# Gate matmuls of the linear recurrence moved to split F32R passes, with the gate weights, the norm-scale buffer and the start of the attention phase rearranged

A Trainium2 kernel in raw Bass, reviewed for correctness before it was run.

## The reference

~~~python
import jax, jax.numpy as jnp
from jax import lax
import numpy as np
D_MODEL = 1024
BATCH = 1
SEQ = 1024
DEPTH = 1
CHUNK = 64
PLE_DIM = 256
EPS = 1e-6
LRU_WIDTH = D_MODEL // 2
LRU_BLOCKS = 8
LRU_BLOCK = LRU_WIDTH // LRU_BLOCKS
CONV_WIDTH = 4
LRU_C = 8.0
N_Q_HEADS = 8
N_KV_HEADS = 2
HEAD_DIM = 64
Q_GROUP = N_Q_HEADS // N_KV_HEADS
WINDOW = 128
WINDOW_CHUNKS = WINDOW // CHUNK
ATTN_WIDTH = N_Q_HEADS * HEAD_DIM
KV_WIDTH = N_KV_HEADS * HEAD_DIM
MIX_WIDTH = LRU_WIDTH + ATTN_WIDTH
IN_WIDTH = 2 * LRU_WIDTH + ATTN_WIDTH + 2 * KV_WIDTH
D_FF = 4 * D_MODEL
NEG_INF = -1e30
kernel_name = "hymba_rglru_swa_sink_alibi_block"
def rmsnorm(x, g):
    xf = x.astype(jnp.float32)
    y = xf * lax.rsqrt(jnp.mean(xf * xf, axis=-1, keepdims=True) + EPS)
    return (y * g.astype(jnp.float32)).astype(x.dtype)
def causal_depthwise_conv(x, w, b):
    s = x.shape[1]
    xp = jnp.pad(x, ((0, 0), (CONV_WIDTH - 1, 0), (0, 0)))
    out = b
    for k in range(CONV_WIDTH):
        out = out + xp[:, k:k + s] * w[k]
    return out
def _lin_rec_combine(e1, e2):
    a1, b1 = e1
    a2, b2 = e2
    return a1 * a2, a2 * b1 + b2
def rg_lru(x, w_a, b_a, w_i, b_i, lam):
    bsz, s, _ = x.shape
    xb = x.reshape(bsz, s, LRU_BLOCKS, LRU_BLOCK)
    r = jax.nn.sigmoid((jnp.einsum('bsnc,ncd->bsnd', xb, w_a).reshape(bsz, s, LRU_WIDTH) + b_a).astype(jnp.float32))
    ig = jax.nn.sigmoid((jnp.einsum('bsnc,ncd->bsnd', xb, w_i).reshape(bsz, s, LRU_WIDTH) + b_i).astype(jnp.float32))
    log_a = LRU_C * r * jax.nn.log_sigmoid(lam.astype(jnp.float32))
    a = jnp.exp(log_a)
    mult = jnp.sqrt(-jnp.expm1(2.0 * log_a))
    bterm = mult * (ig * x.astype(jnp.float32))
    _, h = lax.associative_scan(_lin_rec_combine, (a, bterm), axis=1)
    return h.astype(x.dtype)
def alibi_slopes(n_heads):
    return jnp.power(2.0, -8.0 * jnp.arange(1, n_heads + 1, dtype=jnp.float32) / n_heads)
def chunk_window_attention(q, k, v, sinks):
    bsz, s = q.shape[:2]
    nc = s // CHUNK
    pad = (WINDOW_CHUNKS - 1) * CHUNK
    kw = WINDOW_CHUNKS * CHUNK
    qc = q.reshape(bsz, nc, CHUNK, N_KV_HEADS, Q_GROUP, HEAD_DIM)
    kp = jnp.pad(k, ((0, 0), (pad, 0), (0, 0), (0, 0))).reshape(bsz, nc + WINDOW_CHUNKS - 1, CHUNK, N_KV_HEADS, HEAD_DIM)
    vp = jnp.pad(v, ((0, 0), (pad, 0), (0, 0), (0, 0))).reshape(bsz, nc + WINDOW_CHUNKS - 1, CHUNK, N_KV_HEADS, HEAD_DIM)
    kb = jnp.concatenate([kp[:, w:w + nc] for w in range(WINDOW_CHUNKS)], axis=2)
    vb = jnp.concatenate([vp[:, w:w + nc] for w in range(WINDOW_CHUNKS)], axis=2)
    scores = jnp.einsum('bcqhgd,bckhd->bhgcqk', qc, kb,
                        preferred_element_type=jnp.float32) * (HEAD_DIM ** -0.5)
    qi = jnp.arange(CHUNK)
    kj = jnp.arange(kw)
    dist = jnp.abs(pad + qi[:, None] - kj[None, :]).astype(jnp.float32)
    slopes = alibi_slopes(N_Q_HEADS).reshape(N_KV_HEADS, Q_GROUP)
    bias = -slopes[:, :, None, None, None] * dist[None, None, None]
    key_pos = jnp.arange(nc)[:, None] * CHUNK - pad + kj[None, :]
    valid = (key_pos >= 0)[None, None, None, :, None, :]
    scores = jnp.where(valid, scores + bias[None], NEG_INF)
    sink = jnp.broadcast_to(sinks.astype(jnp.float32).reshape(1, N_KV_HEADS, Q_GROUP, 1, 1, 1),
                            scores.shape[:-1] + (1,))
    probs = jax.nn.softmax(jnp.concatenate([scores, sink], axis=-1), axis=-1)[..., :kw]
    out = jnp.einsum('bhgcqk,bckhd->bcqhgd', probs.astype(v.dtype), vb)
    return out.reshape(bsz, s, ATTN_WIDTH)
def setup_inputs(seed: int = 0) -> dict:
    key = jax.random.key(seed)
    ks = jax.random.split(key, 24)
    f32 = jnp.float32
    def nrm(k, shape, scale):
        return jax.random.normal(k, shape, f32) * scale
    def gain(k, shape):
        return 1.0 + 0.05 * jax.random.normal(k, shape, f32)
    a0 = jax.random.uniform(ks[10], (DEPTH, LRU_WIDTH), f32, 0.9, 0.999)
    base = a0 ** (1.0 / LRU_C)
    lam = jnp.log(base) - jnp.log1p(-base)
    return {
        "x": nrm(ks[0], (BATCH, SEQ, D_MODEL), 1.0),
        "p": nrm(ks[1], (DEPTH, BATCH, SEQ, PLE_DIM), 1.0),
        "g_mix": gain(ks[2], (DEPTH, D_MODEL)),
        "w_in": nrm(ks[3], (DEPTH, D_MODEL, IN_WIDTH), D_MODEL ** -0.5),
        "w_conv": nrm(ks[4], (DEPTH, CONV_WIDTH, LRU_WIDTH), CONV_WIDTH ** -0.5),
        "b_conv": nrm(ks[5], (DEPTH, LRU_WIDTH), 0.02),
        "w_lru_a": nrm(ks[6], (DEPTH, LRU_BLOCKS, LRU_BLOCK, LRU_BLOCK), LRU_BLOCK ** -0.5),
        "b_lru_a": nrm(ks[7], (DEPTH, LRU_WIDTH), 0.02),
        "w_lru_i": nrm(ks[8], (DEPTH, LRU_BLOCKS, LRU_BLOCK, LRU_BLOCK), LRU_BLOCK ** -0.5),
        "b_lru_i": nrm(ks[9], (DEPTH, LRU_WIDTH), 0.02),
        "lru_lambda": lam,
        "sinks": nrm(ks[11], (DEPTH, N_Q_HEADS), 0.5),
        "g_lru_out": gain(ks[12], (DEPTH, LRU_WIDTH)),
        "g_attn_out": gain(ks[13], (DEPTH, ATTN_WIDTH)),
        "w_out": nrm(ks[14], (DEPTH, MIX_WIDTH, D_MODEL), MIX_WIDTH ** -0.5),
        "g_ffn": gain(ks[15], (DEPTH, D_MODEL)),
        "w_ff1": nrm(ks[16], (DEPTH, D_MODEL, D_FF), D_MODEL ** -0.5),
        "w_ff2": nrm(ks[17], (DEPTH, D_FF, D_MODEL), D_FF ** -0.5),
        "g_ple": gain(ks[18], (DEPTH, D_MODEL)),
        "w_ple_gate": nrm(ks[19], (DEPTH, D_MODEL, D_MODEL), D_MODEL ** -0.5),
        "w_ple_proj": nrm(ks[20], (DEPTH, PLE_DIM, D_MODEL), PLE_DIM ** -0.5),
        "g_final": gain(ks[21], (D_MODEL,)),
    }
def reference(x, p, g_mix, w_in, w_conv, b_conv, w_lru_a, b_lru_a, w_lru_i, b_lru_i,
              lru_lambda, sinks, g_lru_out, g_attn_out, w_out, g_ffn, w_ff1, w_ff2,
              g_ple, w_ple_gate, w_ple_proj, g_final):
    bsz, s, _ = x.shape
    o1 = LRU_WIDTH
    o2 = 2 * LRU_WIDTH
    o3 = o2 + ATTN_WIDTH
    o4 = o3 + KV_WIDTH
    for i in range(DEPTH):
        h = rmsnorm(x, g_mix[i])
        z = h @ w_in[i]
        lx, lg = z[..., :o1], z[..., o1:o2]
        q = z[..., o2:o3].reshape(bsz, s, N_Q_HEADS, HEAD_DIM)
        k = z[..., o3:o4].reshape(bsz, s, N_KV_HEADS, HEAD_DIM)
        v = z[..., o4:].reshape(bsz, s, N_KV_HEADS, HEAD_DIM)
        lx = causal_depthwise_conv(lx, w_conv[i], b_conv[i])
        y_lru = rg_lru(lx, w_lru_a[i], b_lru_a[i], w_lru_i[i], b_lru_i[i], lru_lambda[i])
        y_lru = rmsnorm(y_lru * jax.nn.gelu(lg), g_lru_out[i])
        y_att = rmsnorm(chunk_window_attention(q, k, v, sinks[i]), g_attn_out[i])
        x = x + jnp.concatenate([y_lru, y_att], axis=-1) @ w_out[i]
        h = rmsnorm(x, g_ffn[i])
        x = x + jnp.square(jax.nn.relu(h @ w_ff1[i])) @ w_ff2[i]
        gate = jax.nn.sigmoid(rmsnorm(x, g_ple[i]) @ w_ple_gate[i])
        x = x + gate * (p[i] @ w_ple_proj[i])
    return rmsnorm(x, g_final)
_drawn_inputs = setup_inputs
def setup_inputs(seed=0):
    import zlib
    import numpy as np
    out = dict(_drawn_inputs(seed))
    spreads = {}
    factors = {'b_lru_a': 21.369, 'b_lru_i': 8.0, 'g_ple': 25.929}
    for name, (base, spread) in spreads.items():
        noise = np.random.default_rng([zlib.crc32(name.encode()), seed]).standard_normal(out[name].shape)
        drawn = base * np.exp(spread * noise) if base else spread * noise
        out[name] = __import__('jax').numpy.asarray(drawn.astype(out[name].dtype))
    for name, factor in factors.items():
        out[name] = (out[name] * factor).astype(out[name].dtype)
    return out
~~~

## The kernel before

This version passed the check below.

Parts that the change does not touch are left out, as marked.

~~~python
from contextlib import ExitStack
import numpy as np
import concourse.bass as bass
from concourse import mybir
F32 = mybir.dt.float32
F32R = mybir.dt.float32r
ALU = mybir.AluOpType
ACT = mybir.ActivationFunctionType
AX = mybir.AxisListType
P = 128
SEQ = 1024
D = 1024
KD = D // P
HALF = SEQ // 2
LRU = D // 2
LT = LRU // P
ATT = D // 2
HD = 64
NQ, NKV = 8, 2
CHUNK = 64
KVW = NKV * HD
IN_W = 2 * LRU + ATT + 2 * KVW
FF = 4 * D
PLE = 256
EPS = 1e-6
NEG_INF = -1e30
UNITS = SEQ // (2 * CHUNK)
PAD = CHUNK
PIECE = 2048
HP = PIECE // 2
QP = HP // 2
STAGES = 4
IN_PIECES = IN_W // 256
OUT_PIECES = 4
FF_BLOCK = 256
FF_BLOCKS = FF // FF_BLOCK
GATE_PIECES = D // 256
PARTS = ((0, HALF), (HALF, HALF // 2), (HALF + HALF // 2, HALF // 2))
LAST = len(PARTS) - 1
FF_FIRST = IN_PIECES + OUT_PIECES
GATE_FIRST = FF_FIRST + 2 * FF_BLOCKS
IN_GROUPS = 4 * IN_PIECES
L_GROUPS = 16
A_GROUPS = 16
L0 = IN_GROUPS
A0 = L0 + L_GROUPS
MAIN_GROUPS = A0 + A_GROUPS
IN_BANKS = 4
OUT_BANKS = 3
A_BANKS = (1, 2, 0, 3)
GATE_AT = [5, 9, 13, 17]
H_MIX, H_LRU, H_ATT, H_FFN, H_PLE = 0, 16, 24, 32, 48
SS_MIX, SS_LRU, SS_ATT, SS_FFN, SS_PLE, SS_FIN = 0, 2, 4, 6, 8, 10
SQ_TILES = [8, 8, 4, 4, 4, 4, 8, 8, 8, 8] + [KD] * len(PARTS)
SQ_BY = [sum(SQ_TILES[:n + 1]) for n in range(len(SQ_TILES))]
RING = 2
POOL_OUT, DVE_OUT = (6, 7), (0, 1, 2, 3, 4, 5)
OUT_AT = {14: ((0, 0), (1, 0)), 15: ((2, 0), (3, 0)), 16: ((4, 0),), 17: ((5, 0),), 18: ((6, 0),), 19: ((7, 0),),
          21: ((0, 1), (1, 1)), 22: ((2, 1), (3, 1), (4, 1)), 23: ((5, 1), (6, 1), (7, 1))}
LAST_STORES = (slice(0, 1), slice(1, 3), slice(6, 8), slice(3, 5), slice(5, 6))
RING_FREE = 2
VEC = {}
# ... lines 63 to 66 left out
NVEC = sum(v.stop - v.start for v in VEC.values())
def build(nc, x, p, vectors, gates_w, w_in, w_out, w_ff1, w_ff2, w_ple_gate, w_ple_proj, alibi, out):
    ctx = ExitStack()
    with ctx:
        KB = 1024
        base = -(-(nc.sbuf_base) // 32) * 32
        def at(name, offset, shape, dt=F32):
            return nc.alloc_sbuf_tensor_at(name, shape, dt, offset=base + offset)
        def sem(name):
            return ctx.enter_context(nc.semaphore(name))
        XT, HH, HL, WH, WL, ST = 0, 32 * KB, 64 * KB, 96 * KB, 112 * KB, 128 * KB
        T, Y, G, Q = 144 * KB, 160 * KB, 176 * KB, 192 * KB
        KV = 208 * KB
        xT = at("xT", XT, [P, KD, SEQ])
        h_hi = at("h_hi", HH, [P, KD, SEQ], F32R)
        h_lo = at("h_lo", HL, [P, KD, SEQ], F32R)
        w_hi = at("w_hi", WH, [P, 2, PIECE], F32R)
        w_lo = at("w_lo", WL, [P, 2, PIECE], F32R)
        stage = at("stage", ST, [P, STAGES, HP])
        gate_w = at("gate_w", Q, [P, 2, LT, P])
        sq = at("sq", T, [P, RING, HALF])
        acc = at("acc", T + 4 * KB, [P, SEQ])
        lru_r = at("lru_r", T, [P, SEQ])
        lru_i = at("lru_i", T + 4 * KB, [P, SEQ])
        lru_u = at("lru_u", T + 8 * KB, [P, SEQ])
        lru_x = at("lru_x", T + 12 * KB, [P, SEQ])
        yl = at("yl", Y, [P, LT, SEQ])
        gl = at("gl", G, [P, LT, SEQ])
        r_lru = at("r_lru", G + 12 * KB, [P, SEQ])
        qT = at("qT", Q, [P, SEQ // CHUNK, LT, CHUNK])
        kT = at("kT", KV, [P, PAD + SEQ])
        vT = at("vT", KV + 4 * (PAD + SEQ), [P, PAD + SEQ])
        v_win = at("v_win", T + 8 * KB, [P, SEQ // CHUNK, P])
        prob = at("prob", G, [P, 2, 1024])
        probT = at("probT", G + 8 * KB, [P, 1024])
        bias = at("bias", G + 12 * KB, [P, 512])
        scaled = at("scaled", T + 8 * KB, [P, 2, HALF])
        r_ffn = at("r_ffn", KV, [P, SEQ])
        u_hi = at("u_hi", Y, [P, 2, SEQ], F32R)
        u_lo = at("u_lo", Y + 8 * KB, [P, 2, SEQ], F32R)
        relu = at("relu", G, [P, 2, HALF])
        usq = at("usq", G + 4 * KB, [P, 2, HALF])
        pT = at("pT", G + 8 * KB, [P, 2, SEQ])
        pT_hi = at("pT_hi", T, [P, 2, SEQ], F32R)
        pT_lo = at("pT_lo", T + 8 * KB, [P, 2, SEQ], F32R)
        pw_hi = at("pw_hi", Q, [P, PIECE], F32R)
        pw_lo = at("pw_lo", Q + 8 * KB, [P, PIECE], F32R)
        gt = at("gt", G, [P, 2, HALF])
        r_fin = at("r_fin", KV, [P, SEQ])
        sq2 = at("sq2", G + 4 * KB, [P, RING, HALF])
        acc2 = at("acc2", KV + 4 * (PAD + SEQ), [P, SEQ])
        o_ring = at("o_ring", Y, [P, KD, HALF])
        at_byte = KV + 2 * 4 * (PAD + SEQ)
        small = {}
        for name, shape in (("r_mix", [P, SEQ]), ("ident", [P, P]), ("ones", [P, P]), ("vec", [P, NVEC]),
                            ("nsink", [P, 8]), ("eps", [P, 1]),
                            ("lam", [P, 6, LT]), ("nmax", [P, 2, 8]), ("smax", [P, 2, 8]),
                            ("esink", [P, 2, 8]), ("den", [P, 2, 8])):
            small[name] = at(name, at_byte, shape)
            at_byte += -(-4 * int(np.prod(shape[1:])) // 32) * 32
        r_mix, ident, ones, vec = (small[n] for n in ("r_mix", "ident", "ones", "vec"))
        nsink, eps, lam = (small[n] for n in ("nsink", "eps", "lam"))
        nmax, smax, esink, den = (small[n] for n in ("nmax", "smax", "esink", "den"))
        (v_mix, v_conv, v_bconv, v_ba, v_bi, v_lam, v_lru, v_att, v_ffn, v_ple, v_fin, sink) = (
            vec[:, VEC[n]] for n in VEC)
        c_tanh, c_exp = lam[:, 4, :], lam[:, 5, :]
        bank = [ctx.enter_context(nc.psum_tensor(f"bank{i}", [P, HALF], F32)) for i in range(8)]
        x_in = [sem(f"x_in{i}") for i in range(8)]
        stage_in = [sem(f"stage_in{i}") for i in range(STAGES)]
        vec_in, gatew_in, bias_in, p_in = sem("vec_in"), sem("gatew_in"), sem("bias_in"), sem("p_in")
        first_w_in, first_x_in, last_done = sem("first_w_in"), sem("first_x_in"), sem("last_done")
        first_high, first_low = sem("first_high"), sem("first_low")
        out_ready = [sem(f"out_ready{k}") for k in range(KD)]
        out_done = [sem(f"out_done{pair}") for pair in range(KD // 2)]
        consts, w_split, sq_used, p_ready, pool_chain = (
            sem(n) for n in ("consts", "w_split", "sq_used", "p_ready", "pool_chain"))
        main_done, gates_done, ss_done, vt_done, s_done, pt_done, o_done, ff1_done, ff2_done, gate_done, ple_done = (
            sem(n) for n in ("main_done", "gates_done", "ss_done", "vt_done", "s_done", "pt_done", "o_done",
                             "ff1_done", "ff2_done", "gate_done", "ple_done"))
        w_high, h_high, sq_done, rms_done, lam_exp, gates_sig, lru_tanh, lru_exp, lru_root = (
            sem(n) for n in ("w_high", "h_high", "sq_done", "rms_done", "lam_exp", "gates_sig", "lru_tanh",
                             "lru_exp", "lru_root"))
        gelu_done, vt_read, exp_done, pt0_read, u_high, pp_high, gate_sig, x_scaled = (
            sem(n) for n in ("gelu_done", "vt_read", "exp_done", "pt0_read", "u_high", "pp_high", "gate_sig",
                             "x_scaled"))
        dve_chain, lam_abs, lam_ready, h_ready, main_free, conv_done, lru_m2, state_done = (
            sem(n) for n in ("dve_chain", "lam_abs", "lam_ready", "h_ready", "main_free", "conv_done", "lru_m2",
                             "state_done"))
        y_done, y_normed, s_read, max_done, den_done, pt1_read, o_read, pads_ready = (
            sem(n) for n in ("y_done", "y_normed", "s_read", "max_done", "den_done", "pt1_read", "o_read",
                             "pads_ready"))
        relu_done, u_sq, u_ready, y_added, pp_ready, gate_scaled, x_gated, fin_ready = (
            sem(n) for n in ("relu_done", "u_sq", "u_ready", "y_added", "pp_ready", "gate_scaled", "x_gated",
                             "fin_ready"))
        def half(hf):
# ... lines 162 to 210 left out
        def _(sp):
            def load_x(i):
                hf, k = i // 4, 2 * (i % 4)
                sp.dma_start(xT[:, k:k + 2, half(hf)], x.rearrange("(k p) t -> p k t", p=P)[:, k:k + 2, half(hf)]
                             ).then_inc(x_in[i], 16)
            def load_half(s, src):
                if s >= STAGES:
                    sp.wait_ge(w_split, s - STAGES + 1)
                sp.dma_start(stage[:, s % STAGES, :], src).then_inc(stage_in[s % STAGES], 16)
            def load_piece(n, w, i):
                for h in range(2):
                    load_half(2 * n + h, w[i, h])
            sp.dma_start(stage[:, 0, 0:QP], w_in[0, 0, :, 0:QP]).then_inc(first_w_in, 16)
            sp.dma_start(vec[:, :], vectors).then_inc(vec_in, 16)
            sp.dma_start(xT[:, 0, half(0)], x[0:P, half(0)]).then_inc(first_x_in, 16)
            sp.dma_start(stage[:, 0, QP:HP], w_in[0, 0, :, QP:HP]).then_inc(stage_in[0], 16)
            sp.dma_start(xT[:, 1, half(0)], x[P:2 * P, half(0)]).then_inc(x_in[0], 16)
            load_x(1)
            load_half(1, w_in[0, 1])
            load_x(2)
            for i in range(3, 8):
                load_x(i)
            for n in range(1, IN_PIECES):
                load_piece(n, w_in, n)
                if n == 1:
                    sp.dma_start(gate_w[:, :, :, :], gates_w).then_inc(gatew_in, 16)
            load_piece(IN_PIECES, w_out, 0)
            sp.wait_ge(y_normed, LT)
            sp.dma_start(bias[:, :], alibi).then_inc(bias_in, 16)
            for i in range(1, OUT_PIECES):
                load_piece(IN_PIECES + i, w_out, i)
            with sp.Fori(0, FF_BLOCKS) as b:
                for i in range(4):
                    s0 = 2 * FF_FIRST + i
                    sp.wait_ge(w_split, 4 * b + (s0 - STAGES + 1))
                    sp.dma_start(stage[:, s0 % STAGES, :], (w_ff1 if i < 2 else w_ff2)[b, i % 2]
                                 ).then_inc(stage_in[s0 % STAGES], 16)
            for i in range(1 + GATE_PIECES * len(PARTS)):
                if i == 1:
                    load_piece(GATE_FIRST + i, w_ple_proj, 0)
                else:
                    load_piece(GATE_FIRST + i, w_ple_gate, (0 if i == 0 else i - 1) % GATE_PIECES)
            out_tiles = out.rearrange("(k p) t -> p k t", p=P)
            for part in range(LAST):
                for pair in range(KD // 2):
                    k = 2 * pair
                    sp.wait_ge(out_ready[k], part + 1)
                    sp.wait_ge(out_ready[k + 1], part + 1)
                    sp.dma_start(out_tiles[:, k:k + 2, tokens(part)], result(slice(k, k + 2), part)
                                 ).then_inc(out_done[pair], 16)
            for run in LAST_STORES:
                for k in range(run.start, run.stop):
                    sp.wait_ge(out_ready[k], LAST + 1)
                sp.dma_start(out_tiles[:, run, tokens(LAST)], result(run, LAST)).then_inc(last_done, 16)
            for pair in range(KD // 2):
                sp.wait_ge(out_done[pair], 16 * LAST)
            sp.wait_ge(last_done, 16 * len(LAST_STORES))
        @block.gpsimd
        def _(pool):
            pool.memset(ident[:, :], 0.0).then_inc(pool_chain, 1)
            pool.memset(ones[:, :], 1.0).then_inc(consts, 1)
            pool.memset(eps[:, :], EPS).then_inc(consts, 1)
            pool.wait_ge(pool_chain, 1)
            pool.affine_select(out=ident[:, :], in_=ident[:, :], compare_op=ALU.not_equal, fill=1.0,
                               base=0, pattern=[[-1, P]], channel_multiplier=1).then_inc(consts, 1)
            def low(s, dst=None):
                n = s // 2
                pool.wait_ge(w_high, s + 1)
                o = (s % 2) * HP
                lo, hi = (w_lo[:, slot(n), o:o + HP], w_hi[:, slot(n), o:o + HP]) if dst is None else dst
                pool.tensor_tensor(lo, stage[:, s % STAGES, :], hi, ALU.subtract).then_inc(w_split, 1)
            def sums(n, ring, total):
                for i in range(SQ_TILES[n]):
                    add_square(pool, n, i, ring, total)
            def probs(u):
                pool.wait_ge(den_done, u + 1)
                e = prob[:, u % 2, :].rearrange("p (b k) -> p b k", k=P)
                pool.tensor_tensor(e, e, den[:, u % 2, :].unsqueeze(2).to_broadcast([P, 8, P]),
                                   ALU.mult).then_inc(p_ready, 1)
            pool.wait_ge(w_split, 1)
            low(1)
            for i in range(2, KD):
                add_square(pool, SS_MIX + 1, i, sq, acc)
            for n in range(2, IN_PIECES):
                low(2 * n)
                low(2 * n + 1)
                if n == 5:
                    sums(SS_LRU, sq, acc)
                    sums(SS_LRU + 1, sq, acc)
            low(2 * 7)
            low(2 * 7 + 1)
            probs(0)
            probs(1)
            low(2 * 8)
            low(2 * 8 + 1)
            for p_ in range(8):
                if p_ == 4:
                    low(2 * 9)
                    low(2 * 9 + 1)
                if p_ + 2 < UNITS:
                    probs(p_ + 2)
            low(2 * 10)
# ... lines 313 to 316 left out
            sums(SS_FFN + 1, sq, acc)
            with pool.Fori(0, FF_BLOCKS) as b:
                for i in range(4):
                    s0 = 2 * FF_FIRST + 2 + i
                    n0, o = s0 // 2, (s0 % 2) * HP
                    pool.wait_ge(w_high, 4 * b + (s0 + 1))
                    pool.tensor_tensor(w_lo[:, n0 % 2, o:o + HP], stage[:, s0 % STAGES, :],
                                       w_hi[:, n0 % 2, o:o + HP], ALU.subtract).then_inc(w_split, 1)
            sums(SS_PLE, sq2, acc2)
            s0 = 2 * (GATE_FIRST + 1)
# ... lines 327 to 338 left out
            add_square(pool, SS_FIN + LAST, KD - 2, sq2, acc2)
            pool.wait_ge(x_scaled, KD)
            pool.wait_ge(fin_ready, 1)
            for k in POOL_OUT:
                pool.wait_ge(out_done[k // 2], 16)
                pool.tensor_tensor(result(k, LAST), xT[:, k, tokens(LAST)], r_fin[:, tokens(LAST)], ALU.mult
                                   ).then_inc(out_ready[k], 1)
        @block.tensor
        def _(pe):
            def passes(o, whi, wlo, hh, hl, first, last):
                pe.matmul(o, whi, hh, start=first, stop=False)
                pe.matmul(o, whi, hl, start=False, stop=False)
# ... lines 351 to 371 left out
            def first_groups(hf):
                g = 2 * hf
                for k in range(KD):
# ... lines 375 to 378 left out
                    pe.wait_ge(h_ready, H_MIX + 8 * hf + k + 1)
                    for m in range(2):
                        c = k * 256 + m * P
                        last = passes(bank[g + m][:, :], w_hi[:, 0, c:c + P], w_lo[:, 0, c:c + P],
                                      h_hi[:, k, half(hf)], h_lo[:, k, half(hf)], k == 0, k == KD - 1)
                        if k == KD - 1:
                            last.then_inc(main_done, 1)
            def sum_rows(n, total, b):
                pe.wait_ge(sq_used, SQ_BY[n])
                if n >= 1:
                    pe.wait_ge(rms_done, n)
                tok, width = span(n)
                pe.matmul(bank[b][:, 0:width], ones[:, :], total[:, tok], start=True, stop=True
                          ).then_inc(ss_done, 1)
            def gates(j):
                pe.wait_ge(gatew_in, 16)
                pe.wait_ge(conv_done, j + 1)
                for hf in range(2):
                    for i in range(2):
                        b = 4 + 2 * hf + i
                        if j >= 1:
                            pe.wait_ge(gates_sig, 4 * (j - 1) + 2 * hf + i + 1)
                        else:
                            pe.wait_ge(rms_done, SS_MIX + 2)
                        pe.matmul(bank[b][:, :], gate_w[:, i, j, :], lru_x[:, half(hf)], start=True, stop=True
                                  ).then_inc(gates_done, 1)
            def turn_v(i):
                pe.wait_ge(main_free, 4 * 4 + 4)
                pe.wait_ge(pads_ready, 2)
                if i >= 2:
                    pe.wait_ge(vt_read, i - 1)
                else:
                    pe.wait_ge(gates_sig, 16)
                for c in range(4 * i, 4 * i + 4):
                    last = pe.transpose(bank[6 + i % 2][:, (c % 4) * P:(c % 4 + 1) * P],
                                        vT[:, c * CHUNK:c * CHUNK + P], ident[:, :])
                last.then_inc(vt_done, 1)
            def scores(u):
                pe.wait_ge(main_free, IN_GROUPS - (0 if u >= UNITS // 2 else 2))
                for g in range(NKV):
                    if u >= 1:
                        pe.wait_ge(s_read, 2 * (u - 1) + g + 1)
                    else:
                        pe.wait_ge(rms_done, SS_LRU + 2)
                    r = slice(g * HD, (g + 1) * HD)
                    for cp in range(2):
                        c = 2 * u + cp
                        for a in range(2):
                            last = pe.matmul(bank[4 + g][:, (2 * cp + a) * P:(2 * cp + a + 1) * P],
                                             qT[r, c, 2 * a:2 * a + 2, :].rearrange("p a q -> p (a q)"),
                                             kT[r, c * CHUNK:c * CHUNK + P], start=True, stop=True)
# ... lines 430 to 583 left out
        def _(act):
            def high(s, dst=None):
# ... lines 586 to 588 left out
                hi = w_hi[:, slot(n), o:o + HP] if dst is None else dst
                act.activation(hi, stage[:, s % STAGES, :], ACT.Copy).then_inc(w_high, 1)
            def stage_count(s):
                return 16 * (s // STAGES + 1)
            def split_high(i, src, scale, k, hf):
# ... lines 594 to 596 left out
                if scale is None:
                    act.activation(dst, src, ACT.Copy).then_inc(h_high, 1)
                else:
                    act.activation(dst, src, ACT.Copy, scale=scale).then_inc(h_high, 1)
            def square(q, ring, src):
                if q >= RING:
# ... lines 603 to 614 left out
            act.wait_ge(first_w_in, 16)
            act.activation(w_hi[:, 0, 0:QP], stage[:, 0, 0:QP], ACT.Copy).then_inc(first_high, 1)
            act.wait_ge(vec_in, 16)
            act.wait_ge(first_x_in, 16)
            for hf in range(2):
                for k in range(KD):
                    if (k % 2 == 0) if hf or k > 1 else (k == 1):
                        act.wait_ge(x_in[4 * hf + k // 2], 16)
                    split_high(H_MIX + KD * hf + k, xT[:, k, half(hf)], v_mix[:, k:k + 1], k, hf)
                    square(KD * hf + k, sq, xT[:, k, half(hf)])
                    if hf == 0 and k == 0:
                        act.wait_ge(stage_in[0], 16)
                        act.activation(w_hi[:, 0, QP:HP], stage[:, 0, QP:HP], ACT.Copy).then_inc(w_high, 1)
                    if hf == 0 and k == 2:
                        high(1)
                    if hf == 1 and k == 3:
                        root(SS_MIX, 7, r_mix, D)
            root(SS_MIX + 1, 7, r_mix, D)
            act.wait_ge(w_high, 4)
            act.wait_ge(lam_abs, 1)
            act.activation(lam[:, 1, :], lam[:, 0, :], ACT.Exp, scale=-1.0).then_inc(lam_exp, 1)
            def lru_gates(j):
                if j >= 1:
                    act.wait_ge(state_done, j)
                for hf in range(2):
                    for i, (dst, bv) in enumerate(((lru_r, v_ba), (lru_i, v_bi))):
                        act.wait_ge(gates_done, 4 * j + 2 * hf + i + 1)
                        act.activation(dst[:, half(hf)], bank[4 + 2 * hf + i][:, :], ACT.Sigmoid,
                                       bias=bv[:, j:j + 1]).then_inc(gates_sig, 1)
                act.wait_ge(lam_ready, 1)
                act.wait_ge(gates_sig, 4 * j + 4)
                act.activation(lru_u[:, :], lru_r[:, :], ACT.Tanh, scale=c_tanh[:, j:j + 1]).then_inc(lru_tanh, 1)
                act.wait_ge(lru_tanh, j + 1)
                act.activation(lru_r[:, :], lru_r[:, :], ACT.Exp, scale=c_exp[:, j:j + 1]).then_inc(lru_exp, 1)
            for g in range(IN_GROUPS):
                P_, r = g // 4, g % 4
                if r == 0 and P_ >= 1:
                    n = P_ + 1
                    piece_free(act, n - 2)
                    high(2 * n)
                    high(2 * n + 1)
                if g in GATE_AT:
                    lru_gates(GATE_AT.index(g))
                if g - 1 in GATE_AT:
                    j = GATE_AT.index(g - 1)
                    act.wait_ge(lru_m2, j + 1)
                    act.activation(lru_u[:, :], lru_u[:, :], ACT.Sqrt).then_inc(lru_root, 1)
                if g in (15, 18):
                    for j in (2 * (g == 18), 2 * (g == 18) + 1):
                        act.wait_ge(main_free, 12 if g == 15 else 16)
                        act.activation(gl[:, j, :], gl[:, j, :], ACT.Gelu_apprx_tanh).then_inc(gelu_done, 1)
                if g in (20, 21):
                    hf = g - 20
                    act.wait_ge(state_done, LT)
                    for j in range(LT):
                        act.wait_ge(y_done, j + 1)
                        square(SQ_BY[SS_LRU + hf] - 4 + j, sq, yl[:, j, half(hf)])
                if g in (22, 23):
                    root(SS_LRU + g - 22, 5, r_lru, LRU)
                if 21 <= g < 25:
                    i = g - 21
                    act.wait_ge(vt_done, i + 1)
                    act.wait_ge(state_done, LT)
                    act.activation(v_win[:, 4 * i:4 * i + 4, :], bank[6 + i % 2][:, :].rearrange(
                        "p (c d) -> p c d", d=P), ACT.Copy).then_inc(vt_read, 1)
            def exps(u):
                act.wait_ge(max_done, u + 1)
                for i in range(8):
                    e = prob[:, u % 2, i * P:(i + 1) * P]
                    act.activation(e, e, ACT.Exp, bias=nmax[:, u % 2, i:i + 1],
                                   accum_out=den[:, u % 2, i:i + 1]).then_inc(exp_done, 1)
                act.activation(esink[:, u % 2, :], smax[:, u % 2, :], ACT.Exp).then_inc(exp_done, 1)
            def lru_high(hf):
                act.wait_ge(main_done, IN_GROUPS - 2 + 2 * hf)
                for j in range(LT):
                    act.wait_ge(y_normed, 4 * hf + j + 1)
                    split_high(H_LRU + 4 * hf + j, yl[:, j, half(hf)], None, j, hf)
            lru_high(0)
            exps(0)
            exps(1)
            lru_high(1)
            piece_free(act, 6)
            high(2 * 8)
            high(2 * 8 + 1)
            for u in range(UNITS):
                act.wait_ge(pt_done, 2 * u + 1)
                if u >= 1:
                    act.wait_ge(o_done, u)
                act.activation(probT[:, 0:512], bank[6][:, :], ACT.Copy).then_inc(pt0_read, 1)
                if u == 4:
                    piece_free(act, 7)
                    high(2 * 9)
                    high(2 * 9 + 1)
                if u + 2 < UNITS:
                    exps(u + 2)
                if u in (5, 6):
# ... lines 711 to 751 left out
            def ff_high(b, i):
                s0 = 2 * FF_FIRST + 2 + i
                n0, o = s0 // 2, (s0 % 2) * HP
                act.wait_ge(stage_in[s0 % STAGES], 16 * b + stage_count(s0))
                act.activation(w_hi[:, n0 % 2, o:o + HP], stage[:, s0 % STAGES, :], ACT.Copy).then_inc(w_high, 1)
            def ff_block(b, first):
                act.wait_ge(y_added, 16 * b + 4)
# ... lines 759 to 770 left out
            for i in range(4):
                k, hf = i % 2, i // 2
                act.activation(pT_hi[:, k, half(hf)], pT[:, k, half(hf)], ACT.Copy).then_inc(pp_high, 1)
            with act.Fori(1, FF_BLOCKS) as b:
                ff_block(b, False)
# ... lines 776 to 800 left out
            def final_scale(k):
                act.wait_ge(sq_done, SQ_BY[SS_FIN + LAST - 1] + k + 1)
                x_k = xT[:, k, tokens(LAST)]
                act.activation(x_k, x_k, ACT.Copy, scale=v_fin[:, k:k + 1]).then_inc(x_scaled, 1)
            for q in range(len(PARTS) * KD):
                sigmoid(q)
# ... lines 807 to 822 left out
        def _(dve):
# ... lines 824 to 828 left out
            def split_low(i, src, scale, k, hf):
# ... lines 830 to 833 left out
                if scale is None:
                    dve.tensor_tensor(o, src, hi, ALU.subtract).then_inc(h_ready, 1)
                else:
                    dve.scalar_tensor_tensor(out=o, in0=src, scalar=scale, in1=hi, op0=ALU.mult,
                                             op1=ALU.subtract).then_inc(h_ready, 1)
            def invert(n, dst):
                dve.wait_ge(rms_done, n + 1)
                link(dve.reciprocal(dst[:, span(n)[0]], dst[:, span(n)[0]]))
# ... lines 842 to 873 left out
            def conv(j):
# ... lines 875 to 879 left out
                for s in (1, 2, 3):
# ... lines 881 to 886 left out
                    else:
                        ins.then_inc(conv_done, 1)
            def decays(j):
                dve.wait_ge(lru_exp, j + 1)
# ... lines 891 to 895 left out
                dve.tensor_scalar(lru_u[:, :], lru_u[:, :], 1e-34, None, ALU.max).then_inc(lru_m2, 1)
                dve.wait_ge(conv_done, j + 1)
                link(dve.tensor_tensor(lru_x[:, :], lru_i[:, :], lru_x[:, :], ALU.mult))
            def states(j):
                dve.wait_ge(lru_root, j + 1)
                link(dve.tensor_tensor(lru_x[:, :], lru_x[:, :], lru_u[:, :], ALU.mult))
                dve.tensor_tensor_scan(yl[:, j, :], lru_r[:, :], lru_x[:, :], 0.0, ALU.mult, ALU.add
                                       ).then_inc(state_done, 1)
            dve.memset(kT[:, 0:PAD], 0.0).then_inc(pads_ready, 1)
            dve.memset(vT[:, 0:PAD], 0.0).then_inc(pads_ready, 1)
            dve.wait_ge(first_high, 1)
            dve.tensor_tensor(w_lo[:, 0, 0:QP], stage[:, 0, 0:QP], w_hi[:, 0, 0:QP], ALU.subtract
# ... lines 908 to 919 left out
            for k in range(KD):
# ... lines 921 to 923 left out
                if k in (2, 3):
# ... lines 925 to 929 left out
                    dve.wait_ge(w_high, k + 1)
                    dve.tensor_tensor(w_k[1], stage[:, k, :], w_k[0], ALU.subtract).then_inc(w_split, 1)
                if k == 7:
                    invert(SS_MIX, r_mix)
            evac(0)
            evac(1)
            invert(SS_MIX + 1, r_mix)
            evac(2)
            evac(3)
            conv(0)
            decay()
            def multiply_y(j):
                dve.wait_ge(gelu_done, j + 1)
                dve.wait_ge(state_done, j + 1)
                dve.tensor_tensor(yl[:, j, :], yl[:, j, :], gl[:, j, :], ALU.mult).then_inc(y_done, 1)
            def norm_y(hf):
                for j in range(LT):
                    dve.wait_ge(sq_done, SQ_BY[SS_LRU + hf] - 3 + j)
                    dve.scalar_tensor_tensor(out=yl[:, j, half(hf)], in0=yl[:, j, half(hf)],
                                             scalar=v_lru[:, j:j + 1], in1=r_lru[:, half(hf)],
                                             op0=ALU.mult, op1=ALU.mult).then_inc(y_normed, 1)
            def low_y(hf):
                for j in range(LT):
                    dve.wait_ge(y_normed, 4 * hf + j + 1)
                    split_low(H_LRU + 4 * hf + j, yl[:, j, half(hf)], None, j, hf)
            def softmax_front(u):
                if u >= 2:
                    dve.wait_ge(pt_done, 2 * (u - 1))
                s = prob[:, u % 2, :]
                for g in range(NKV):
                    dve.wait_ge(s_done, 2 * u + g + 1)
                    dve.scalar_tensor_tensor(
                        out=s[:, g * 512:(g + 1) * 512].rearrange("p (c k) -> p c k", c=2),
                        in0=bank[4 + g][:, :].rearrange("p (c k) -> p c k", c=2), scalar=HD ** -0.5,
                        in1=bias[:, g * 256:(g + 1) * 256].unsqueeze(1).to_broadcast([P, 2, 256]),
                        op0=ALU.mult, op1=ALU.add).then_inc(s_read, 1)
# ... lines 966 to 981 left out
            def read_o(u):
                dve.wait_ge(o_done, u + 1)
                dve.tensor_copy(qT[:, 2 * u:2 * u + 2, :, :],
                                bank[3][:, :].rearrange("p (c j q) -> p c j q", c=2, q=CHUNK)).then_inc(o_read, 1)
            def add_l(g):
                n, hf, m = g // 8, (g % 8) // 4, g % 4
# ... lines 988 to 990 left out
            for g in range(4, IN_GROUPS - 2):
                if g + 1 in GATE_AT[1:]:
                    conv(GATE_AT.index(g + 1))
                evac(g)
                if g - 1 in GATE_AT:
                    decays(GATE_AT.index(g - 1))
                if g - 2 in GATE_AT:
                    states(GATE_AT.index(g - 2))
                if g == 17:
                    multiply_y(0)
                    multiply_y(1)
                if g == 20:
                    multiply_y(2)
                    multiply_y(3)
                if g == 24:
                    invert(SS_LRU, r_lru)
                    norm_y(0)
            low_y(0)
            dve.wait_ge(bias_in, 16)
            dve.wait_ge(y_done, LT)
            softmax_front(0)
            invert(SS_LRU + 1, r_lru)
            softmax_sum(0)
            softmax_front(1)
            norm_y(1)
            evac(IN_GROUPS - 2)
            evac(IN_GROUPS - 1)
            low_y(1)
            for u in range(UNITS):
                if u >= 1:
                    read_o(u - 1)
                if u + 1 < UNITS:
                    softmax_sum(u + 1)
                add_l(2 * u)
                dve.wait_ge(pt_done, 2 * u + 2)
                if u >= 1:
                    dve.wait_ge(o_done, u)
                dve.tensor_copy(probT[:, 512:1024], bank[7][:, :]).then_inc(pt1_read, 1)
                if u + 2 < UNITS:
                    softmax_front(u + 2)
                add_l(2 * u + 1)
                if u == 6:
                    for j in range(LT):
                        split_low(H_ATT + j, q_tile(j, 0), v_att[:, j:j + 1], LT + j, 0)
                        add_square(dve, SS_ATT, j, sq, acc)
            invert(SS_ATT, r_mix)
            read_o(UNITS - 1)
            for j in range(LT):
# ... lines 1039 to 1068 left out
            def hidden(b, j):
# ... lines 1070 to 1081 left out
                dve.tensor_tensor(u_lo[:, m, half(hf)], usq[:, j % 2, :], u_hi[:, m, half(hf)],
                                  ALU.subtract).then_inc(u_ready, 1)
            def add_ff(b, q):
                hf, m = q // KD, q % KD
                dve.wait_ge(ff2_done, 16 * b + (q + 1))
                dst = xT[:, m, half(hf)]
                dve.tensor_tensor(dst, bank[4 + q % 4][:, :], dst, ALU.add).then_inc(y_added, 1)
            for j in range(4):
                if j == 2:
                    invert(SS_FFN + 1, r_ffn)
                hidden(0, j)
            for q in range(16):
                add_ff(0, q)
                if q >= 12:
# ... lines 1096 to 1098 left out
                    dve.tensor_tensor(pT_lo[:, k, half(hf)], pT[:, k, half(hf)], pT_hi[:, k, half(hf)],
                                      ALU.subtract).then_inc(pp_ready, 1)
            with dve.Fori(1, FF_BLOCKS - 1) as b:
                for j in range(4):
# ... lines 1103 to 1120 left out
            def gate_add(q):
# ... lines 1122 to 1124 left out
                dve.wait_ge(ple_done, q + 1)
                dve.tensor_tensor(g, bank[2 + q % 2][:, 0:width], g, ALU.mult).then_inc(x_gated, 1)
                dve.wait_ge(x_gated, 2 * q + 1)
                dve.tensor_tensor(x_q, x_q, g, ALU.add).then_inc(x_gated, 1)
# ... lines 1129 to 1156 left out
def kernel(**inputs):
# ... lines 1158 to 1194 left out
    dist = np.abs(CHUNK + np.tile(np.arange(CHUNK), 2)[:, None] - np.arange(2 * CHUNK)[None, :])
# ... lines 1196 to 1198 left out
    args = {n: nc.dram_tensor(f"in_{n}", a.shape, mybir.dt.from_np(a.dtype), kind="ExternalInput").ap()
            for n, a in arrays.items()}
    out = nc.dram_tensor("out_x", (D, SEQ), F32, kind="ExternalOutput").ap()
# ... lines 1202 to 1205 left out
~~~

## The change

The RG-LRU gate products were plain fp32 matmuls. They now run as the same three-pass high/low F32R product the rest of the kernel uses: ACT rounds the weights and the conv output to high parts, Pool subtracts to get the low parts, and PE runs `passes`. The raw gate weights borrow the body of `kT`, and the four split buffers borrow `qT`, since neither is needed until later. `r_lru` moves off the space of `bias`, so the bias load can start as soon as `gl` is consumed. The second half's `norm_y` moves ahead of `softmax_front(1)`.

~~~diff
--- before.py
+++ after.py
@@ -82,18 +82,22 @@
         h_lo = at("h_lo", HL, [P, KD, SEQ], F32R)
         w_hi = at("w_hi", WH, [P, 2, PIECE], F32R)
         w_lo = at("w_lo", WL, [P, 2, PIECE], F32R)
         stage = at("stage", ST, [P, STAGES, HP])
-        gate_w = at("gate_w", Q, [P, 2, LT, P])
+        gate_w = at("gate_w", KV + 4 * PAD, [P, 2, LT, P])
+        gw_hi = at("gw_hi", Q, [P, 2, LT, P], F32R)
+        gw_lo = at("gw_lo", Q + 4 * KB, [P, 2, LT, P], F32R)
+        gx_hi = at("gx_hi", Q + 8 * KB, [P, SEQ], F32R)
+        gx_lo = at("gx_lo", Q + 12 * KB, [P, SEQ], F32R)
         sq = at("sq", T, [P, RING, HALF])
         acc = at("acc", T + 4 * KB, [P, SEQ])
         lru_r = at("lru_r", T, [P, SEQ])
         lru_i = at("lru_i", T + 4 * KB, [P, SEQ])
         lru_u = at("lru_u", T + 8 * KB, [P, SEQ])
         lru_x = at("lru_x", T + 12 * KB, [P, SEQ])
         yl = at("yl", Y, [P, LT, SEQ])
         gl = at("gl", G, [P, LT, SEQ])
-        r_lru = at("r_lru", G + 12 * KB, [P, SEQ])
+        r_lru = at("r_lru", G + 4 * KB, [P, SEQ])
         qT = at("qT", Q, [P, SEQ // CHUNK, LT, CHUNK])
         kT = at("kT", KV, [P, PAD + SEQ])
         vT = at("vT", KV + 4 * (PAD + SEQ), [P, PAD + SEQ])
         v_win = at("v_win", T + 8 * KB, [P, SEQ // CHUNK, P])
@@ -132,8 +136,9 @@
         c_tanh, c_exp = lam[:, 4, :], lam[:, 5, :]
         bank = [ctx.enter_context(nc.psum_tensor(f"bank{i}", [P, HALF], F32)) for i in range(8)]
         x_in = [sem(f"x_in{i}") for i in range(8)]
         stage_in = [sem(f"stage_in{i}") for i in range(STAGES)]
+        gw_high, gw_split, gx_high, gx_low = (sem(n) for n in ("gw_high", "gw_split", "gx_high", "gx_low"))
         vec_in, gatew_in, bias_in, p_in = sem("vec_in"), sem("gatew_in"), sem("bias_in"), sem("p_in")
         first_w_in, first_x_in, last_done = sem("first_w_in"), sem("first_x_in"), sem("last_done")
         first_high, first_low = sem("first_high"), sem("first_low")
         out_ready = [sem(f"out_ready{k}") for k in range(KD)]
@@ -234,9 +239,9 @@
                 load_piece(n, w_in, n)
                 if n == 1:
                     sp.dma_start(gate_w[:, :, :, :], gates_w).then_inc(gatew_in, 16)
             load_piece(IN_PIECES, w_out, 0)
-            sp.wait_ge(y_normed, LT)
+            sp.wait_ge(y_done, LT)
             sp.dma_start(bias[:, :], alibi).then_inc(bias_in, 16)
             for i in range(1, OUT_PIECES):
                 load_piece(IN_PIECES + i, w_out, i)
             with sp.Fori(0, FF_BLOCKS) as b:
@@ -290,11 +295,23 @@
             pool.wait_ge(w_split, 1)
             low(1)
             for i in range(2, KD):
                 add_square(pool, SS_MIX + 1, i, sq, acc)
+            pool.wait_ge(gw_high, 1)
+            pool.tensor_tensor(gw_lo[:, :, :, :], gate_w[:, :, :, :], gw_hi[:, :, :, :], ALU.subtract
+                               ).then_inc(gw_split, 1)
+            def gate_input_low(j):
+                if j >= 1:
+                    pool.wait_ge(gates_done, 4 * j)
+                for hf in range(2):
+                    pool.wait_ge(gx_high, 2 * j + hf + 1)
+                    pool.tensor_tensor(gx_lo[:, half(hf)], lru_x[:, half(hf)], gx_hi[:, half(hf)], ALU.subtract
+                                       ).then_inc(gx_low, 1)
             for n in range(2, IN_PIECES):
                 low(2 * n)
                 low(2 * n + 1)
+                if n - 2 < LT:
+                    gate_input_low(n - 2)
                 if n == 5:
                     sums(SS_LRU, sq, acc)
                     sums(SS_LRU + 1, sq, acc)
             low(2 * 7)
@@ -390,19 +407,19 @@
                 tok, width = span(n)
                 pe.matmul(bank[b][:, 0:width], ones[:, :], total[:, tok], start=True, stop=True
                           ).then_inc(ss_done, 1)
             def gates(j):
-                pe.wait_ge(gatew_in, 16)
-                pe.wait_ge(conv_done, j + 1)
+                pe.wait_ge(gw_split, 1)
                 for hf in range(2):
+                    pe.wait_ge(gx_low, 2 * j + hf + 1)
                     for i in range(2):
                         b = 4 + 2 * hf + i
                         if j >= 1:
                             pe.wait_ge(gates_sig, 4 * (j - 1) + 2 * hf + i + 1)
                         else:
                             pe.wait_ge(rms_done, SS_MIX + 2)
-                        pe.matmul(bank[b][:, :], gate_w[:, i, j, :], lru_x[:, half(hf)], start=True, stop=True
-                                  ).then_inc(gates_done, 1)
+                        passes(bank[b][:, :], gw_hi[:, i, j, :], gw_lo[:, i, j, :], gx_hi[:, half(hf)],
+                               gx_lo[:, half(hf)], True, True).then_inc(gates_done, 1)
             def turn_v(i):
                 pe.wait_ge(main_free, 4 * 4 + 4)
                 pe.wait_ge(pads_ready, 2)
                 if i >= 2:
@@ -632,8 +649,14 @@
             root(SS_MIX + 1, 7, r_mix, D)
             act.wait_ge(w_high, 4)
             act.wait_ge(lam_abs, 1)
             act.activation(lam[:, 1, :], lam[:, 0, :], ACT.Exp, scale=-1.0).then_inc(lam_exp, 1)
+            act.wait_ge(gatew_in, 16)
+            act.activation(gw_hi[:, :, :, :], gate_w[:, :, :, :], ACT.Copy).then_inc(gw_high, 1)
+            def gate_input_high(j):
+                act.wait_ge(conv_done, j + 1)
+                for hf in range(2):
+                    act.activation(gx_hi[:, half(hf)], lru_x[:, half(hf)], ACT.Copy).then_inc(gx_high, 1)
             def lru_gates(j):
                 if j >= 1:
                     act.wait_ge(state_done, j)
                 for hf in range(2):
@@ -653,8 +676,9 @@
                     piece_free(act, n - 2)
                     high(2 * n)
                     high(2 * n + 1)
                 if g in GATE_AT:
+                    gate_input_high(GATE_AT.index(g))
                     lru_gates(GATE_AT.index(g))
                 if g - 1 in GATE_AT:
                     j = GATE_AT.index(g - 1)
                     act.wait_ge(lru_m2, j + 1)
@@ -690,10 +714,10 @@
                     act.wait_ge(y_normed, 4 * hf + j + 1)
                     split_high(H_LRU + 4 * hf + j, yl[:, j, half(hf)], None, j, hf)
             lru_high(0)
             exps(0)
+            lru_high(1)
             exps(1)
-            lru_high(1)
             piece_free(act, 6)
             high(2 * 8)
             high(2 * 8 + 1)
             for u in range(UNITS):
@@ -942,8 +966,9 @@
                 dve.wait_ge(gelu_done, j + 1)
                 dve.wait_ge(state_done, j + 1)
                 dve.tensor_tensor(yl[:, j, :], yl[:, j, :], gl[:, j, :], ALU.mult).then_inc(y_done, 1)
             def norm_y(hf):
+                invert(SS_LRU + hf, r_lru)
                 for j in range(LT):
                     dve.wait_ge(sq_done, SQ_BY[SS_LRU + hf] - 3 + j)
                     dve.scalar_tensor_tensor(out=yl[:, j, half(hf)], in0=yl[:, j, half(hf)],
                                              scalar=v_lru[:, j:j + 1], in1=r_lru[:, half(hf)],
@@ -1002,18 +1027,16 @@
                 if g == 20:
                     multiply_y(2)
                     multiply_y(3)
                 if g == 24:
-                    invert(SS_LRU, r_lru)
                     norm_y(0)
             low_y(0)
             dve.wait_ge(bias_in, 16)
             dve.wait_ge(y_done, LT)
             softmax_front(0)
-            invert(SS_LRU + 1, r_lru)
+            norm_y(1)
             softmax_sum(0)
             softmax_front(1)
-            norm_y(1)
             evac(IN_GROUPS - 2)
             evac(IN_GROUPS - 1)
             low_y(1)
             for u in range(UNITS):
~~~

## The check

The check is the build for the chip, then a run in the instruction-level simulator with its race detector on. The run must end, and the outputs must be finite and agree with the reference within bounds. The ways it can end:

A. it passes
B. a data race: two accesses to the same memory (SBUF, PSUM or DRAM) that nothing orders, a PSUM bank conflict among them
C. a semaphore race: a wait that different increments can meet, or an increment or clear that is not ordered with a wait and can change what the wait sees
D. deadlock or hang: instructions wait on each other for ever, whether the build finds the cycle, the simulator stops, or the run times out
E. NaN or inf turns up in an output or on the way
F. wrong values: finite, but they differ from the reference by more than the check allows
G. a read of memory that was never written or still holds another tile's data, or an access out of bounds
H. the build refuses the kernel: no space, an operand or instruction that the hardware rules do not allow, or a check of the builder such as low-precision accumulation
I. the chip stops the program with an error

## The review, before the run

**Raw weights over `kT`.** `gate_w` covers KV+256 to KV+4352. That is exactly `kT[:, PAD:]`, so it touches neither zero pad (`kT` pad KV..+256, `vT` pad from +4352). Its readers are ACT's `gw_hi` copy, after `gatew_in` 16, and Pool's `gw_lo`, after `gw_high` 1. The shown waits (`turn_v` at `main_free` 20, the gelus at 12 and 16) put K and V in piece 4, so `kT` is first written by evac(16) or later. That evac needs group 16 from PE, which has already passed `pe.wait_ge(gw_split, 1)`. Ordered.

**Split buffers over `qT`.** `gw_hi`, `gw_lo`, `gx_hi` and `gx_lo` fill Q..Q+16 KB. `qT` is written from group 20. DVE runs `states(3)` at g=19, behind `lru_root` ← `lru_m2` ← `lru_exp` ← `gates_done` 16. Every gate matmul has ended by then.

**Reuse of `gx_*` over j.**
- ACT rewrites `gx_hi` for j after `lru_gates(j-1)` has waited up to `gates_done` 4j.
- Pool rewrites `gx_lo` after `pool.wait_ge(gates_done, 4 * j)`.
- PE's wait on `gx_low` 2j+hf+1 covers `gx_hi` too, since Pool waited `gx_high` first.
- `lru_x` gains ACT and Pool as readers. `decays(j)` overwrites it only after `lru_exp` j+1, which follows both `gx_low` increments.

**Counts.** `gx_high` and `gx_low` each get 2 per j, 8 in all; the last waits are at 8. `gates_done` stays 4 per j, because only the last matmul of `passes` increments. Each new semaphore has one producer.

**Deadlock, gates.** Pool's `gate_input_low(j)` follows low(2j+4) and low(2j+5). These need ACT's highs at g=4j+4, hence PE groups through 4j+3. `conv(j)` already follows evac(4j+3), so `gates(j)` was already placed after those groups. ACT issues the highs at g=4,8,12,16 and `gate_input_high` at 5,9,13,17. The lows for the next PE piece precede each new Pool wait. Pool's wait on `gw_high` adds only the gate load, which SP issues without blocking.

**Deadlock, attention start.**
- `norm_y(1)` needs `rms_done` 4, which ACT gives at g=23.
- `softmax_sum(0)` needs `exps(0)`, which still precedes `lru_high(1)`.
- `lru_high(1)` needs `main_done` 28 and `y_normed` 8. Groups 26 and 27 need banks freed by evac(22) and evac(23). Nothing there needs `exps(1)`.
- `probs(1)` waits for `softmax_sum(1)`, which comes after `low_y(1)` in both versions.

**`bias`.** It covers G+12..14 KB, part of `gl` tile 3. `sp.wait_ge(y_done, LT)` is after `multiply_y(3)`, the last read; `r_lru` is no longer there.

**`r_lru` at G+4 KB.** This is `gl` tile 1 and the whole of `prob[:, 1, :]`. ACT's root at g=22 follows its own `y_done` waits up to 4 at g=20. `softmax_front(0)` writes only `prob[:, 0, :]`. `softmax_front(1)` overwrites `r_lru` after `norm_y(1)`, on the same engine. Half 0's reads are closed by `low_y(0)` waiting `y_normed` 4.

Half 1's reads have no wait of their own before the overwrite. `softmax_sum(0)` lies between; it must add the sink and invert `den`, a dependent pair that should carry a `link` wait. Finishing a later DVE instruction implies `norm_y(1)` finished, as PE's single increment after four transposes already assumes. This is the least trusted place, since those lines are not shown.

**Operands and numerics.** F32R outputs come from ACT Copy and Pool subtract, as in `high` and `low`. The 3-free-dimension access on `gate_w` is contiguous. N=512 fills one bank, and each gate group has its own bank with start on its first pass. Dropping low×low leaves an error far below the bounds for sigmoid inputs. `norm_y` still inverts each half exactly once, since both separate `invert` calls were removed.

A 88%, B 5%, C 1%, D 2%, E 0.5%, F 1.5%, G 0.5%, H 1.5%, I 0%.
Forecast: A.

## The result

The version passed the check.

## Which parts matter

Each of these was run through the same check:

- the change without its part at lines 294 to 397 (from `for n in range(2, IN_PIECES):`) of the kernel before: failed with a data race ("RaceCondition: Single-core race (core 0) / READ(gw_hi_56) without proper synchronization with prior op WRITE(gw_hi_56) which is Activation instruction #40, but this READ is only synchronized with Activation instructions through #38. / Prior Instruction I-3575 : ACT Activation wait:S[gatew_in]>=16 out=[dt.float32r@gw_hi_56_set:[[1024, 128], [1, 1024]]] in=[dt.float32@gate_w_55_set:[[1024, 128], [1, 1024]], 0, 1, 0] func=ActivationFunctionType.Copy  update:S[gw_high]++1")

## Why

The change lives on borrowed memory and on orderings that pass through a third engine.

**PE reading parts that ACT wrote.** No PE wait names `gw_high` or `gx_high`. PE waits `pe.wait_ge(gw_split, 1)` and `pe.wait_ge(gx_low, 2 * j + hf + 1)`. Pool raises these only after its own `pool.wait_ge(gw_high, 1)` and `pool.wait_ge(gx_high, 2 * j + hf + 1)`, so both the high and the low parts are covered.

The run with a part left out decides this place. The part left out holds the Pool block and PE's two new waits, so PE waits on `gatew_in` and `conv_done` again, while the split matmuls stay. The checker then reported a read of `gw_hi_56` not ordered after ACT's write, synchronized only "through #38" while the write is "#40". With Pool's subtract gone, the only readers of `gw_hi` left in the shown code are the gate matmuls. That run reports one error, so it does not test `gx_hi` or the unwritten low parts separately.

**Reusing the one pair of input buffers.** Before ACT rewrites `gx_hi` for j, `lru_gates(j-1)` has waited up to `4 * (j - 1) + 2 + 1 + 1` = 4j on `gates_done`. Pool has `pool.wait_ge(gates_done, 4 * j)`. `passes` returns its last matmul and only that one increments, so 4 per j remains true. Pool's wait repeats an ordering it already has: ACT raises `gx_high` to 2j+1 after `lru_gates(j-1)` has waited for `gates_done` 4j, and Pool waits on that `gx_high` before it writes `gx_lo` (leaving Pool's wait out was not run).

**`lru_x`.** ACT and Pool now read it instead of PE. DVE overwrites it in `decays(j)`, after `dve.wait_ge(lru_exp, j + 1)`. That stands behind `gates_done` 4j+4, hence behind `gx_low` 2j+2.

**Borrowed space.** `gate_w` runs from KV+256 to KV+4352, exactly `kT` without its pad, so the early memsets of the two pads do not touch it. At `Q` its 4 KB would have lain exactly on the new `gw_hi`. The split buffers fill the 16 KB of `qT`, which is written only after the last gate product.

**`r_lru` and `bias`.** `bias` takes 2 KB at G+12 KB. The old wait on `y_normed` protected the first half of `r_lru`, which lay there. With `r_lru` at G+4 KB, `sp.wait_ge(y_done, LT)` has only `gl` to protect. Weakening the wait without moving `r_lru` would have let the DMA write over scales that `norm_y(0)` was still reading (not run).

**`r_lru` and `prob`.** G+4 KB is also `prob[:, 1, :]`. So `norm_y(1)` had to come before `softmax_front(1)`. In the old order, `softmax_front(1)` would have put scores in place of the scales before `norm_y(1)` read them for the second half (not run).

**Not settled.** No run isolates the address moves, the new order of `norm_y(1)`, or the swap of `exps(1)` and `lru_high(1)`. Whether `softmax_sum(0)` supplies the wait between the last read of `r_lru` and the write of `prob[:, 1, :]` cannot be read from the lines shown. The pass says only that the checker accepted the order. The size of the numerical error is not shown either.

## On a chip

No run on a chip is shown. The VectorE page of the Trainium skill reports that back-to-back dependent VectorE instructions can read stale data without a semaphore; it measured read-after-write, so the overwrite of `r_lru` by `softmax_front(1)` soon after `norm_y(1)` reads it is not settled by that page. How closely the simulator's rounding of `F32R` copies matches the chip is also not shown.

## The review in hindsight

The forecast was right. The deciding step was the sentence "PE's wait on `gx_low` 2j+hf+1 covers `gx_hi` too, since Pool waited `gx_high` first". The same step for `gw_split` and `gw_hi` is not written out; the review notes that Pool's `gw_lo` runs after `gw_high` 1. The run without the Pool block and PE's new waits failed on that kind of edge, for `gw_hi`.

One argument is given on a thin ground. For the reads of `r_lru` before `softmax_front(1)` the review says a later DVE instruction finishing implies `norm_y(1)` finished, "as PE's single increment after four transposes already assumes". The example it gives is from another engine. The TensorE page of the skill supports in-order completion for matmuls, which is not by itself evidence for VectorE; but the same page calls the VectorE queue strict FIFO, and that supports the step. The other half of the argument, a linked pair inside `softmax_sum(0)`, was marked as resting on lines not shown, and the place was named as the least trusted, which is fair. The pass does not confirm that reasoning; it shows only that the checker raised nothing there.

## What to carry to other kernels

When an operand is now produced by two engines in series, check that the consumer waits on the last producer and that this producer itself waited on the first. A wait left on the raw input does not order the consumer after the engines that work on that input later: here the run with the old PE waits and without the Pool block failed with a race on the high part. Do this for each buffer that a changed matmul reads, not only for the one its wait seems to name.
